# A change to a kernel

A Trainium2 kernel in Tile for eight cores. Each change is traced through the code before it is run; then its result is given, and at the end why.

## The inputs

From the reference program:

~~~python
D_MODEL = 1024
BATCH = 1
SEQ = 512
DEPTH = 1
HEAD_DIM = 64
D_MIX = D_MODEL
NSA_WIDTH = D_MIX // 2
NSA_HEADS = NSA_WIDTH // HEAD_DIM
NSA_KV_HEADS = 2
NSA_GQA = NSA_HEADS // NSA_KV_HEADS
KV_WIDTH = NSA_KV_HEADS * HEAD_DIM
CMP_BLOCK = 32
CMP_STRIDE = 16
CMP_HIDDEN = 2 * HEAD_DIM
SEL_BLOCK = 64
SEL_TOPK = 16
WINDOW = 512
Q_BLOCK = 64
N_BRANCH = 3
RWKV_WIDTH = D_MIX - NSA_WIDTH
RWKV_HEADS = RWKV_WIDTH // HEAD_DIM
DECAY_LORA = 64
AAA_LORA = 64
GATE_LORA = 128
D_FF = 4 * D_MODEL
RMS_EPS = 1e-6
GN_EPS = HEAD_DIM * 1e-5
NEG_BIG = -1e30
FORCED_SCORE = 1e6
NSA_SIZES = (NSA_WIDTH,) + (KV_WIDTH,) * 6 + (NSA_HEADS * N_BRANCH,)
RWKV_SIZES = (RWKV_WIDTH,) * 3 + (DECAY_LORA, AAA_LORA, GATE_LORA)
NSA_COLS = sum(NSA_SIZES)
RWKV_COLS = sum(RWKV_SIZES)
D_IN_PROJ = NSA_COLS + RWKV_COLS
kernel_name = 'hybrid_nsa_rwkv7_layer'
_first_inputs = setup_float32
_narrow_inputs = setup_float32
~~~

The reference program's inputs, by name, type and shape, before any split over the cores:

~~~text
x: bfloat16 [1, 512, 1024]
ln_mix_g: bfloat16 [1, 1024]
w_in: bfloat16 [1, 1024, 3096]
nsa_gate_b: bfloat16 [1, 24]
q_norm_g: bfloat16 [1, 64]
kc_norm_g: bfloat16 [1, 64]
ks_norm_g: bfloat16 [1, 64]
kw_norm_g: bfloat16 [1, 64]
cmp_k_pos: bfloat16 [1, 32, 64]
cmp_k_w1: bfloat16 [1, 2048, 128]
cmp_k_w2: bfloat16 [1, 128, 64]
cmp_v_pos: bfloat16 [1, 32, 64]
cmp_v_w1: bfloat16 [1, 2048, 128]
cmp_v_w2: bfloat16 [1, 128, 64]
rwkv_mu: bfloat16 [1, 1792]
rwkv_w0: bfloat16 [1, 512]
rwkv_w2: bfloat16 [1, 64, 512]
rwkv_a0: bfloat16 [1, 512]
rwkv_a2: bfloat16 [1, 64, 512]
rwkv_g2: bfloat16 [1, 128, 512]
rwkv_k_k: bfloat16 [1, 512]
rwkv_k_a: bfloat16 [1, 512]
rwkv_r_k: bfloat16 [1, 8, 64]
rwkv_lnx_w: bfloat16 [1, 512]
rwkv_lnx_b: bfloat16 [1, 512]
w_out: bfloat16 [1, 1024, 1024]
ln_ffn_g: bfloat16 [1, 1024]
w_ff1: bfloat16 [1, 1024, 4096]
w_ff2: bfloat16 [1, 4096, 1024]
~~~

## The kernel

This version passes the check below. Parts that the changes do not touch are left out, as marked.

~~~python
import numpy as np
import ml_dtypes
import concourse.bass as bass
from concourse import mybir
F32 = mybir.dt.float32
BF = mybir.dt.bfloat16
AF = mybir.ActivationFunctionType
OP = mybir.AluOpType
AX = mybir.AxisListType
T = 512
D = 1024
C1 = -0.5 * float(np.exp(-0.5))
NEG = -1.0e30
EIGHT = ("core_a", "core_b", "hbm")
def input_shard_spec():
    return {
        "nsa_gate_b": (None, EIGHT),
        "rwkv_w0": (None, EIGHT),
        "rwkv_a0": (None, EIGHT),
        "rwkv_w2": (None, None, EIGHT),
        "rwkv_a2": (None, None, EIGHT),
        "rwkv_g2": (None, None, EIGHT),
# ... lines 23 to 59 left out
def kernel(tc, ins, outs):
# ... lines 61 to 75 left out
    ):
        def bank(tag, bufs, dt=F32, p=128, f=512):
            return ps.tile([p, f], dt, name=tag, tag=tag, bufs=bufs)
        def mm(**kw):
            return bank("mm", 4, **kw)
        def cb(**kw):
            return bank("cb", 4, **kw)
        cst = keep.tile([128, 1152], BF, name="cst")
        tab = keep.tile([128, 640], F32, name="tab")
        valid = keep.tile([128, 4, 32], BF, name="valid")
# ... lines 86 to 93 left out
        wo = keep.tile([128, 8, 1024], BF, name="wo")
        f1 = keep.tile([128, 8, 2048], BF, name="f1")
        f2 = keep.tile([128, 16, 1024], BF, name="f2")
        xres = keep.tile([128, 1024], BF, name="xres")
        mine = keep.tile([128, 2, 4, 128], BF, name="mine")
        va = keep.tile([128, 8], F32, name="va")
        vec = keep.tile([128, 46], F32, name="vec")
        eps = keep.tile([128, 4], F32, name="eps")
        zer = keep.tile([128, 128], BF, name="zer")
        nc.gpsimd.memset(zer[:], 0.0)
        onesb = keep.tile([128, 4], BF, name="onesb")
        nc.gpsimd.memset(onesb[:], 1.0)
        onesf = keep.tile([128, 64], F32, name="onesf")
# ... lines 107 to 113 left out
        warm = sb.tile([128, 512], BF, name="warm", tag="sqy")
        nc.gpsimd.memset(warm[:], 0.5)
        xt_ = [pr.tile([128, 1024], BF, name="x", tag="x", bufs=4) for _ in range(4)]
        xd = ins["x"][0].rearrange("(t p) d -> p t d", p=128)
        gbc = pr.tile([128, 1024], BF, name="gbc")
        wi = ins["w_in"][0].rearrange("(k p) c -> p k c", p=128)
        w_lo = pr.tile([128, 8, 128], BF, name="w_lo")
        w_xg = pr.tile([128, 8, 128], BF, name="w_xg")
        w_kq = pr.tile([128, 8, 2, 64], BF, name="w_kq")
        w_vr = pr.tile([128, 8, 2, 64], BF, name="w_vr")
        w_ks = sb.tile([128, 8, 2, 64], BF, name="w_ks")
        w_kv = sb.tile([128, 8, 2, 64], BF, name="w_kv")
        w_tm = sb.tile([128, 8, 131], BF, name="w_tm")
        R0 = 1304
        ra = pr.tile([8, 128], BF, name="ra")
        rb_ = sb.tile([46, 128], BF, name="rb")
# ... lines 130 to 152 left out
        w2d = sb.tile([128, 2, 64], BF, name="w2d")
        nc.gpsimd.dma_start(out=w2d[0:64, 0, :], in_=ins["rwkv_w2"][0])
        nc.gpsimd.dma_start(out=w2d[64:128, 0, :], in_=ins["rwkv_a2"][0])
        g2 = sb.tile([128, 64], BF, name="g2")
# ... lines 157 to 162 left out
        cw1 = sb.tile([128, 2, 16, 128], BF, name="cw1")
        cw2 = sb.tile([128, 2, 64], BF, name="cw2")
# ... lines 165 to 169 left out
        gb = sb.tile([128, 3], BF, name="gb")
# ... lines 171 to 180 left out
        ss = sb.tile([128, 4], F32, name="ss")
        rsd = sb.tile([128, 4], F32, name="rsd")
        xT = sb.tile([128, 8, 512], BF, name="xT")
        junk = pr.tile([128, 1024], BF, name="junk", bufs=1)
        ENG = mybir.EngineType
        b13 = []
        def proj_tiles2(p, parts, toks):
            for o, ws in parts:
                for t in toks:
                    i = t % 2
                    for k in range(8):
                        for p0, w in ws:
                            m = w.shape[-1]
                            nc.tensor.matmul(p[p0 : p0 + m, o + i * 128 : o + i * 128 + 128], lhsT=w[:, k, :], rhs=xT[:, k, t * 128 : t * 128 + 128], start=(k == 0), stop=(k == 7))
        def proj13(hf, toks):
            proj_tiles2(b13[hf], ((0, [(0, w_lo)]), (256, [(0, w_kq[:].rearrange("p k a c -> p k (a c)"))])), toks)
# ... lines 197 to 226 left out
        omu = keep.tile([128, 4], F32, name="omu")
        nc.vector.tensor_scalar(out=omu[:], in0=va[:, 0:4], scalar1=-1.0, scalar2=1.0, op0=OP.mult, op1=OP.add)
        gs = keep.tile([128, 4], F32, name="gs")
# ... lines 230 to 232 left out
        hb = keep.tile([128, 2], F32, name="hb")
# ... lines 234 to 238 left out
        def rdma(**kw):
            i1 = nc.gpsimd.dma_start(**kw)
            tc.add_manual_dep(i1.ins, last_pow.ins.name, nosync(), reason="after the norms")
# ... lines 242 to 251 left out
        for nm, pool in (("z3", pr), ("z4", pr), ("z1", sb), ("z2", sb)):
            zs[nm] = pool.tile([128, 512], F32, name=nm)
        bnd = pr.tile([128, 4], F32, name="bnd")
        def shift_mix(p, n0, n, rows, j, nm, prev=None):
            z = zs[nm][rows]
            nc.scalar.activation(z[:, n0 : n0 + n], p, AF.Identity, scale=omu[rows, j : j + 1])
            nc.vector.scalar_tensor_tensor(out=z[:, n0 + 1 : n0 + n], in0=p[:, 0 : n - 1], scalar=va[rows, j : j + 1], in1=z[:, n0 + 1 : n0 + n], op0=OP.mult, op1=OP.add)
            if prev is not None:
                nc.vector.scalar_tensor_tensor(out=z[:, n0 : n0 + 1], in0=prev, scalar=va[rows, j : j + 1], in1=z[:, n0 : n0 + 1], op0=OP.mult, op1=OP.add)
            return z[:, n0 : n0 + n]
        f32t = lambda nm, p=128, pool=pr: pool.tile([p, 512], F32, name=nm)
        lo = pr.tile([128, 512], BF, name="lo")
        thw, tha, e2, ea = (f32t(n) for n in ("thw", "tha", "e2", "ea"))
        gf, tg_ = tha, zs["z4"]
        sg = sb.tile([128, 512], BF, name="sg")
        ones = pr.tile([128, 256], F32, name="ones")
        nc.gpsimd.memset(ones[:], 1.0)
        Ls = pr.tile([128, 513], F32, name="Ls")
        nc.gpsimd.memset(Ls[:, 0:1], 0.0)
        wst = sb.tile([64, 4], F32, name="wst")
        sqk = pr.tile([128, 512], BF, name="sqk")
        ssk = pr.tile([128, 4], F32, name="ssk")
        rsk = pr.tile([128, 4], F32, name="rsk")
        bk = sb.tile([128, 4, 128], BF, name="bk")
        ar = sb.tile([128, 4, 2, 128], BF, name="ar")
        vb = pr.tile([128, 512], BF, name="vb")
        vt = sb.tile([128, 4, 64], BF, name="vt")
        bkt = sb.tile([128, 4, 128], BF, name="bkt")
        tanhs = []
        c4 = lambda ap: ap.rearrange("p (c t) -> p c t", t=128)
        def window(ap, n):
            return bass.AP(tensor=ap.tensor, offset=ap.offset, ap=[list(ap.ap[0]), [128, 2], [1, n]])
        d1 = pr.tile([128, 4, 129], F32, name="d1")
        qf = sb.tile([128, 512], F32, name="qf")
# ... lines 286 to 304 left out
        def head_a2(hf):
            s = 256 * hf
            cs = slice(2 * hf, 2 * hf + 2)
            psk = cb()
            for i in range(2):
                nc.tensor.matmul(psk[:, i : i + 1], lhsT=sqk[0:64, s + i * 128 : s + i * 128 + 128], rhs=pairones[0:64, 0:1], start=True, stop=True)
            nc.vector.tensor_scalar(out=ssk[:, cs], in0=psk[:, 0:2], scalar1=1e-24, scalar2=None, op0=OP.max)
            nc.gpsimd.tensor_tensor(out=rsk[:, cs], in0=ssk[:, cs], in1=eps[:, 2:4], op=OP.pow)
        prks = {}
        def head_b1(hf):
            s = 256 * hf
            hs = slice(s, s + 256)
            cs = slice(2 * hf, 2 * hf + 2)
            z1 = zs["z1"][:, hs]
            dg = pr.tile([128, 2, 128], F32, name="dg", bufs=2)
            nc.vector.tensor_tensor(out=dg[:], in0=ident.unsqueeze(1).broadcast_to([128, 2, 128]), in1=rsk[:, cs].unsqueeze(2).broadcast_to([128, 2, 128]), op=OP.mult)
            prk = cb()
            nc.tensor.matmul(prk[0:64, 0:256], lhsT=onesf[:], rhs=dg[:].rearrange("p a t -> p (a t)"), start=True, stop=True)
            prks[hf] = prk
        def head_b2(hf):
# ... lines 325 to 329 left out
            nc.vector.tensor_tensor_scan(out=Ls[:, 1 + s : 257 + s], data0=thw[:, hs], data1=ones[:], initial=Ls[:, s : s + 1] if hf else 0.0, op0=OP.add, op1=OP.add)
            mid = c4(Ls[:, 1 + s : 257 + s])[:, :, 63:64]
            nc.vector.tensor_tensor(out=d1[:, cs, :], in0=window(Ls[:, s : s + 257], 129), in1=mid.broadcast_to([128, 2, 129]), op=OP.subtract)
            nc.scalar.activation(e2[:, hs], d1[:, cs, 1:129], AF.Exp, scale=-C1)
# ... lines 334 to 337 left out
            nc.vector.scalar_tensor_tensor(out=z1[0:64], in0=z1[0:64], scalar=va[0:64, 4:5], in1=prk[0:64, 0:256], op0=OP.mult, op1=OP.mult)
            nc.vector.tensor_tensor(out=bk[:, cs], in0=c4(z1), in1=c4(gf[:, hs]), op=OP.mult)
            nc.vector.scalar_tensor_tensor(out=ar[0:64, cs, 0, :], in0=c4(z1[0:64]), scalar=-1.0, in1=c4(ea[0:64, hs]), op0=OP.mult, op1=OP.mult)
            nc.vector.tensor_copy(ar[64:128, cs, 0, :], ar[0:64, cs, 0, :])
        def r_part(hf):
            s = 256 * hf
            hs = slice(s, s + 256)
            cs = slice(2 * hf, 2 * hf + 2)
            z2 = zs["z2"][:, hs]
            nc.vector.tensor_tensor(out=ar[64:128, cs, 1, :], in0=c4(z2[64:128]), in1=c4(ea[64:128, hs]), op=OP.mult)
            nc.scalar.copy(ar[0:64, cs, 1, :], ar[64:128, cs, 1, :])
        i64 = ident[0:64, 0:64]
        v2 = lambda ap: ap.rearrange("p (c a) -> p c a", c=2)
        def evac(dst, src, eng):
            if eng == 0:
                nc.vector.tensor_copy(dst, src)
            else:
                nc.scalar.copy(dst, src)
# ... lines 356 to 358 left out
        def tl(name, *shape):
            tag = {"ee20": "q40", "ee21": "q41", "ee40": "q80", "ee41": "q81", "ee0": "q20", "ee1": "q21", "xa10": "s10", "xa11": "s11", "xa20": "s20", "xa21": "s21", "xa30": "s30", "xa31": "s31"}.get(name, name)
            return md.tile([128, *shape], BF, name=name, tag=tag)
        sqn = {"q2": 0, "q4": 1, "q8": 0, "ee2": 0, "ee4": 1}
        def squares(h, src, name, want=(0, 1)):
            dst = tl(name + str(h.i), 2, 2, 128)
            p = cb()
            for i in range(2):
                for a in want:
                    nc.tensor.matmul(p[:, i * 256 + a * 128 : i * 256 + a * 128 + 128], lhsT=src(i, 1 - a), rhs=src(i, a), start=True, stop=True)
            pv_ = p[:].rearrange("p (c a t) -> p c a t", c=2, a=2)
            if len(want) == 2:
                evac(dst[:], pv_, (sqn[name] + h.i + 1) % 2)
            else:
                evac(dst[:, :, want[0], :], pv_[:, :, want[0], :], (sqn[name] + h.i + 1) % 2)
            return dst
        def apply(h, lhs, rhs, name, add=True):
            dst = tl(name + str(h.i), 2, 128)
            p = cb()
            for i in range(2):
                o = p[:, i * 128 : i * 128 + 128]
                nc.tensor.matmul(o, lhsT=lhs(i), rhs=rhs[:, i], start=True, stop=True)
            pv_ = p[:, 0:256].rearrange("p (c t) -> p c t", c=2)
            if add:
                nc.vector.tensor_tensor(out=dst[:], in0=pv_, in1=rhs[:], op=OP.add)
            else:
                nc.vector.tensor_copy(dst[:], pv_)
            return dst
        def s_pre(h):
            pt = cb()
            for i in range(2):
                c = 2 * h.i + i
                nc.tensor.matmul(pt[:, 128 + i * 128 : 256 + i * 128], lhsT=bk[:, c, :], rhs=ident, start=True, stop=True)
                nc.tensor.matmul(pt[:, i * 64 : i * 64 + 64], lhsT=vb[0:64, c * 128 : c * 128 + 128], rhs=center[0:64, 0:64], start=True, stop=True)
            cs = slice(2 * h.i, 2 * h.i + 2)
            nc.scalar.copy(vt[:, cs], v2(pt[:, 0:128]))
            nc.scalar.copy(bkt[:, cs], v2(pt[:, 128:384]))
        def s_mats(h):
            h.dd, h.oo, h.ak, h.rk, h.rb = (tl(n + str(h.i), 2, k * 128) for n, k in (("dd", 2), ("oo", 1), ("ak", 1), ("rk", 1), ("rb", 1)))
            pA = cb()
            for i in range(2):
                c = 2 * h.i + i
                nc.tensor.matmul(pA[:, i * 128 : i * 128 + 128], lhsT=bk[0:64, c], rhs=ar[0:64, c, 0], start=True, stop=True)
                nc.tensor.matmul(pA[:, 256 + i * 128 : 384 + i * 128], lhsT=ar[0:64, c, 0], rhs=bk[0:64, c], start=True, stop=True)
            nc.vector.tensor_tensor(out=h.dd[:].rearrange("p a (c t) -> p a c t", c=2), in0=pA[:].rearrange("p (a c t) -> p a c t", a=2, c=2), in1=m_dd.rearrange("p (a t) -> p a t", a=2).unsqueeze(2).broadcast_to([128, 2, 2, 128]), op=OP.mult)
            nc.scalar.copy(h.oo[:], v2(pA[:, 256:512]))
            nc.gpsimd.tensor_tensor(out=h.oo[:], in0=h.oo[:], in1=m_off.unsqueeze(1).broadcast_to([128, 2, 128]), op=OP.mult)
        def s_mats2(h):
# ... lines 407 to 411 left out
            raw = md.tile([128, 3, 2, 128], BF, name="raw", bufs=2)
# ... lines 413 to 418 left out
        def s_q2(h):
            h.q2 = squares(h, lambda i, a: h.dd[:, 1 - a, i * 128 : i * 128 + 128], "q2")
            h.s1 = tl("s1" + str(h.i), 2, 128)
            nc.gpsimd.tensor_tensor(out=h.s1[:], in0=v2(h.dd[:, 0]), in1=ident.unsqueeze(1).broadcast_to([128, 2, 128]), op=OP.add)
        def s_xr(h):
            h.xr = tl("xr" + str(h.i), 2, 128)
            p = cb()
            for i in range(2):
                c = 2 * h.i + i
                nc.tensor.matmul(p[:, i * 128 : i * 128 + 64], lhsT=ar[0:64, c, 0], rhs=i64, start=True, stop=True)
                nc.tensor.matmul(p[:, i * 128 + 64 : i * 128 + 128], lhsT=h.ak[:, i], rhs=vt[:, c], start=True, stop=True)
            nc.scalar.copy(h.xr[:], v2(p[:, 0:256]))
        def s_q4(h):
            h.q4 = squares(h, lambda i, a: h.q2[:, i, a], "q4")
            h.s2 = apply(h, lambda i: h.q2[:, i, 0], h.s1, "s2")
        def s_q8(h):
            h.q8 = squares(h, lambda i, a: h.q4[:, i, a], "q8", want=(0,))
            h.s3 = apply(h, lambda i: h.q4[:, i, 0], h.s2, "s3")
        def s_s4(h):
            h.s4 = apply(h, lambda i: h.q8[:, i, 0], h.s3, "s4")
        def s_ee(h):
            h.ee = tl("ee" + str(h.i), 2, 2, 128)
            p = cb()
            for i in range(2):
                nc.tensor.matmul(p[:, i * 256 : i * 256 + 128], lhsT=h.s4[:, i], rhs=h.oo[:, i], start=True, stop=True)
                nc.tensor.matmul(p[:, i * 256 + 128 : i * 256 + 256], lhsT=h.oo[:, i], rhs=h.s4[:, i], start=True, stop=True)
            evac(h.ee[:], p[:].rearrange("p (c a t) -> p c a t", c=2, a=2), h.i)
            h.x1 = apply(h, lambda i: h.s4[:, i], h.xr, "xa1", add=False)
        def s_ee2(h):
            h.ee2 = squares(h, lambda i, a: h.ee[:, i, a], "ee2")
            h.x2 = apply(h, lambda i: h.ee[:, i, 1], h.x1, "xa2")
        def s_ee4(h):
            h.ee4 = squares(h, lambda i, a: h.ee2[:, i, a], "ee4", want=(1,))
            h.x3 = apply(h, lambda i: h.ee2[:, i, 1], h.x2, "xa3")
        def s_xf(h):
            h.xf = apply(h, lambda i: h.ee4[:, i, 1], h.x3, "xa4")
        qt = md.tile([64, 4, 128], BF, name="qt")
        hw = md.tile([64, 3, 64], F32, name="hw")
        gt = md.tile([64, 2, 64], BF, name="gt")
        ms = md.tile([64, 4, 64], BF, name="ms")
        def s_state(h):
            cset = (0, 1) if h.i == 0 else (2,)
            pG = cb()
            for n_, c in enumerate(cset):
                i = c - 2 * h.i
                o = pG[0:64, n_ * 64 : n_ * 64 + 64]
                nc.tensor.matmul(o, lhsT=bkt[:, c, 0:64], rhs=h.xf[:, i, 64:128], start=True, stop=False)
                nc.tensor.matmul(o, lhsT=bkt[:, c, 64:128], rhs=vt[:, c], start=False, stop=True)
                if c > 0:
                    o = pG[0:64, 128:192]
                    nc.tensor.matmul(o, lhsT=h.xf[:, i, 0:64], rhs=bkt[:, c, 0:64], start=True, stop=False)
                    nc.tensor.matmul(o, lhsT=i64, rhs=i64, start=False, stop=True)
            nc.scalar.copy(gt[:, h.i], pG[0:64, 128:192])
            n = len(cset)
            c0 = cset[0]
            nc.vector.tensor_tensor(out=hw[:, c0 : c0 + n], in0=pG[0:64, 0 : n * 64].rearrange("p (c v) -> p c v", c=n), in1=wst[:, c0 : c0 + n].unsqueeze(2).broadcast_to([64, n, 64]), op=OP.mult)
            if h.i == 0:
                nc.vector.tensor_copy(ms[:, 1], hw[:, 0])
            pQ = cb()
            for i in range(2):
                c = 2 * h.i + i
                o = pQ[0:64, i * 128 : i * 128 + 128]
                nc.tensor.matmul(o, lhsT=h.xf[:, i, 0:64], rhs=h.rb[:, i], start=True, stop=False)
                nc.tensor.matmul(o, lhsT=i64, rhs=ar[0:64, c, 1], start=False, stop=True)
            nc.scalar.copy(qt[:, 2 * h.i : 2 * h.i + 2], v2(pQ[0:64, 0:256]))
        def s_state2(h):
            c = 1 + h.i
            pm = cb()
            nc.tensor.matmul(pm[0:64, 0:64], lhsT=gt[:, c - 1], rhs=ms[:, c], start=True, stop=True)
            nc.vector.scalar_tensor_tensor(out=ms[:, c + 1], in0=pm[0:64, 0:64], scalar=wst[:, c : c + 1], in1=hw[:, c], op0=OP.mult, op1=OP.add)
        gg = md.tile([64, 512], F32, name="gg", tag="w_ks")
        gw = md.tile([64, 512], F32, name="gw", tag="gbc")
        rk = md.tile([128, 512], BF, name="rk", tag="vb")
        bv = md.tile([64, 512], F32, name="bv", tag="e2")
        sqy = md.tile([128, 512], BF, name="sqy", tag="sqy")
        rsy = md.tile([64, 512], F32, name="rsy", tag="junk")
        z2 = zs["z2"]
        def s_gate():
            pg = cb()
            nc.tensor.matmul(pg[0:64, :], lhsT=g2[:], rhs=sg[:], start=True, stop=True)
            nc.scalar.copy(gg[:], pg[0:64, :])
            nc.scalar.activation(gw[:], pg[0:64, :], AF.Identity, scale=vec[0:64, 0:1])
            nc.gpsimd.tensor_tensor(out=c4(rk[64:128]), in0=ar[64:128, :, 1, :], in1=bk[64:128], op=OP.mult)
            pb = cb()
            nc.tensor.matmul(pb[0:64, :], lhsT=rkm[64:128], rhs=rk[64:128], start=True, stop=True)
            nc.vector.tensor_tensor(out=bv[:], in0=pb[0:64, :], in1=z2[0:64], op=OP.mult)
            nc.vector.scalar_tensor_tensor(out=bv[:], in0=bv[:], scalar=vec[0:64, 1:2], in1=gg[:], op0=OP.add, op1=OP.mult)
        def s_out(h):
            hs = slice(256 * h.i, 256 * h.i + 256)
            cs = slice(2 * h.i, 2 * h.i + 2)
            pY = cb()
            for i in range(2):
                c = 2 * h.i + i
                o = pY[0:64, i * 128 : i * 128 + 128]
                nc.tensor.matmul(o, lhsT=vt[:, c], rhs=h.rk[:, i], start=True, stop=False)
                nc.tensor.matmul(o, lhsT=h.xf[:, i, 64:128], rhs=h.rb[:, i], start=False, stop=(c == 0))
                if c > 0:
                    nc.tensor.matmul(o, lhsT=ms[:, c], rhs=qt[:, c], start=False, stop=True)
            nc.scalar.activation(sqy[0:64, hs], pY[0:64, 0:256], AF.Square)
            nc.vector.tensor_tensor(out=gw[:, hs], in0=pY[0:64, 0:256], in1=gw[:, hs], op=OP.mult)
        def s_out2(h):
            hs = slice(256 * h.i, 256 * h.i + 256)
            cs = slice(2 * h.i, 2 * h.i + 2)
            pvr = cb()
            nc.tensor.matmul(pvr[0:64, 0:256], lhsT=pairmean[0:64, 0:64], rhs=sqy[0:64, hs], start=True, stop=True)
            rsqrt_into(rsy[:, hs], pvr[0:64, 0:256], eps[0:64, 1:2])
            nc.vector.tensor_tensor(out=rsy[:, hs], in0=rsy[:, hs], in1=gw[:, hs], op=OP.mult)
            nc.vector.tensor_tensor(out=mine[64:128, 0, cs, :], in0=c4(rsy[:, hs]), in1=c4(bv[:, hs]), op=OP.add)
            nc.vector.tensor_copy(mine[64:128, 1, cs, :], mine[64:128, 0, cs, :])
        hv[0].i, hv[1].i = 0, 1
        h0, h1 = hv
        wv = lambda w: w[:].rearrange("p k a c -> p k (a c)")
        fillers = []
        def fill(n):
            for _ in range(n):
                if fillers:
                    fillers.pop(0)()
        def drain_to(mark):
            while mark not in done and fillers:
                fillers.pop(0)()
        done = set()
        late = {}
        def rsqrt_into(dst, src, bias, scale=1.0):
            i1 = nc.scalar.activation(dst, src, AF.Ln, scale=scale, bias=bias)
            tc.add_manual_dep(i1.ins, pre.ins.name, nosync(), reason="table order")
            nc.scalar.activation(dst, dst, AF.Exp, scale=-0.5)
        def add_project(w, after, mark):
            box = []
            def step(k):
                if k == 0:
                    box.append(mm())
                p = box[0]
                nc.tensor.matmul(p[:], lhsT=w[:, k, :], rhs=xT[:, k, :], start=(k == 0), stop=(k == 7))
                if k == 7:
                    late[mark] = lambda: after(p)
                    done.add(mark)
            fillers.extend((lambda k=k: step(k)) for k in range(8))
        kf = sb.tile([128, 512], F32, name="kf", tag="z3")
        kcs = md.tile([128, 2, 8, 34], BF, name="kcs")
        vsw = sb.tile([128, 4, 128], BF, name="vsw")
        gl = sb.tile([128, 4, 3], F32, name="gl")
        def after_ks(p):
            nc.scalar.copy(kf[:], p[:])
        def after_vr(p):
            shift_mix(p[:], 0, 512, slice(0, 128), 1, "z2")
            nc.gpsimd.tensor_copy(vb[0:64, :], zs["z2"][0:64])
        def after_kv(p):
            for j in range(2):
                src = p[64 * j : 64 * j + 64].rearrange("p (n a u) -> p u a n", a=8, u=2)
                nc.scalar.copy(kcs[0:64, j, :, 1:33], src[:, 0])
                nc.vector.tensor_copy(kcs[64:128, j, :, 1:33], src[:, 1])
        def after_xg(p):
            shift_mix(p[:], 0, 512, slice(0, 128), 3, "z4")
            z4 = zs["z4"]
            nc.vector.tensor_scalar(out=z4[:], in0=z4[:], scalar1=-1.0, scalar2=80.0, op0=OP.mult, op1=OP.min)
        def gate_act():
            z4 = zs["z4"]
            i1 = nc.scalar.activation(z4[:], z4[:], AF.Exp)
            tc.add_manual_dep(i1.ins, last_exp[-1].ins.name, nosync(), reason="keep the softmax first")
            nc.scalar.activation(z4[:], z4[:], AF.Ln, bias=1.0)
            nc.scalar.activation(sg[:], z4[:], AF.Exp, scale=-1.0)
# ... lines 580 to 600 left out
        def norm_sq(p, rows, name):
            sq = sb.tile([128, 512], BF, name=name + "_sq", tag={"qn": "lo", "kn": "kn_sq"}[name])
            nc.gpsimd.tensor_tensor(out=sq[rows], in0=p[rows], in1=p[rows], op=OP.mult)
            nrm[name] = sq
        def head_norm(p, rows, gvec, name):
            sq = nrm[name]
            pm_ = mm()
            nc.tensor.matmul(pm_[rows], lhsT=pairmean[rows, rows], rhs=sq[rows], start=True, stop=True)
            rs = sb.tile([128, 512], F32, name=name + "_rs", tag={"qn": "w_kq", "kn": "w_lo"}[name])
            rsqrt_into(rs[rows], pm_[rows], eps[rows, 0:1])
            o = sb.tile([128, 512], BF, name=name)
            nc.vector.scalar_tensor_tensor(out=o[rows], in0=p[rows], scalar=gvec[rows], in1=rs[rows], op0=OP.mult, op1=OP.mult)
            return o
        U = [(3, 0), (3, 1), (2, 0), (2, 1), (1, 0), (1, 1), (0, 0), (0, 1)]
        hy = md.tile([128, 2, 31], F32, name="hy")
        hh = md.tile([128, 2, 31], BF, name="hh")
        vcm = md.tile([32, 64], BF, name="vcm")
        sqc = md.tile([64, 31], BF, name="sqc")
        rsc = md.tile([64, 31], F32, name="rsc")
        kcn = md.tile([64, 32], BF, name="kcn")
        hx = md.tile([128, 2, 31], F32, name="hx")
        hb2 = md.tile([128, 2], F32, name="hb2")
        cbx = {}
        def add_compress():
            def step(j, a0):
                if j == 0 and a0 == 0:
                    cbx["ph"] = mm()
                    nc.tensor.matmul(cbx["ph"][:, 0:66], lhsT=zer[:], rhs=cst[:, 0:66], start=True, stop=False)
                ph = cbx["ph"]
                for a in range(a0, a0 + 4):
                    u = 0 if a < 8 else 1
                    nc.tensor.matmul(ph[:, j * 33 + u : j * 33 + u + 32], lhsT=cw1[:, j, a, :], rhs=kcs[:, j, a % 8, 2 * u : 2 * u + 32], start=False, stop=(j == 1 and a == 15))
            fillers.extend((lambda j=j, a=a: step(j, a)) for j in range(2) for a in range(0, 16, 4))
            fillers.append(lambda: done.add("cmp"))
        def compress_gelu():
            ph = cbx["ph"]
            phv = ph[:, 0:66].rearrange("p (j n) -> p j n", j=2)
            nc.scalar.copy(hb2[:], phv[:, :, 0])
            nc.vector.tensor_tensor(out=hb2[:], in0=phv[:, :, 32], in1=hb2[:], op=OP.add)
            nc.vector.tensor_tensor(out=hx[:], in0=phv[:, :, 1:32], in1=hb2[:].unsqueeze(2).broadcast_to([128, 2, 31]), op=OP.add)
            gelu_c = 2.0 * float(np.sqrt(2.0 / np.pi))
            nc.gpsimd.tensor_tensor(out=hy[:], in0=hx[:], in1=hx[:], op=OP.mult)
            nc.gpsimd.tensor_scalar(out=hy[:], in0=hy[:], scalar1=0.044715, scalar2=1.0, op0=OP.mult, op1=OP.add)
            nc.gpsimd.tensor_tensor(out=hy[:], in0=hy[:], in1=hx[:], op=OP.mult)
            nc.gpsimd.tensor_scalar(out=hy[:], in0=hy[:], scalar1=-60.0 / gelu_c, scalar2=None, op0=OP.max)
        def compress_gelu2():
            gelu_c = 2.0 * float(np.sqrt(2.0 / np.pi))
            i1 = nc.scalar.activation(hy[:], hy[:], AF.Exp, scale=-gelu_c)
            tc.add_manual_dep(i1.ins, last_exp[-1].ins.name, nosync(), reason="keep the softmax first")
            nc.vector.tensor_scalar(out=hy[:], in0=hy[:], scalar1=1.0, scalar2=None, op0=OP.add)
            nc.vector.reciprocal(hy[:], hy[:])
            nc.vector.tensor_tensor(out=hh[:], in0=hx[:], in1=hy[:], op=OP.mult)
        def compress_b():
            ph = cbx["ph"]
            pk, pk2 = ph[:, 128:256], ph[:, 256:320]
            nc.tensor.matmul(pk[0:64, 0:31], lhsT=cw2[:, 0], rhs=hh[:, 0], start=True, stop=True)
            nc.tensor.matmul(pk[0:31, 64:128], lhsT=hh[:, 1], rhs=cw2[:, 1], start=True, stop=True)
            nc.scalar.copy(vcm[0:31], pk[0:31, 64:128])
            nc.scalar.activation(sqc[:], pk[0:64, 0:31], AF.Square)
        def compress_c():
            ph = cbx["ph"]
            pk, pk2 = ph[:, 128:256], ph[:, 256:320]
            nc.tensor.matmul(pk2[0:64, 0:31], lhsT=pairmean[0:64, 0:64], rhs=sqc[:], start=True, stop=True)
            rsqrt_into(rsc[:], pk2[0:64, 0:31], eps[0:64, 0:1])
            nc.gpsimd.memset(kcn[:], 0.0)
            nc.vector.scalar_tensor_tensor(out=kcn[:, 0:31], in0=pk[0:64, 0:31], scalar=vec[0:64, 5:6], in1=rsc[:], op0=OP.mult, op1=OP.mult)
        den = md.tile([128, 4, 3], F32, name="den")
        wg = md.tile([128, 4, 3], F32, name="wg")
        pOs = []
        def get_pO():
            if not pOs:
                pOs.append(mm())
                nc.tensor.matmul(pOs[0][:], lhsT=zer[:], rhs=cst[:, 0:512], start=True, stop=False)
            return pOs[0]
        def busy(n, stop=False):
            nc.tensor.matmul(get_pO()[64:128, 0:n], lhsT=zer[:, 0:64], rhs=cst[:, 0:n], start=False, stop=stop)
        pes = {}
        last_exp = []
        def unit_a(t, b):
            n = 128 * (t + 1)
            h0 = b * 64
            pS = mm()
            nc.tensor.matmul(pS[:, 0:n], lhsT=qn[h0 : h0 + 64, t * 128 : t * 128 + 128], rhs=kn[h0 : h0 + 64, 0:n], start=True, stop=True)
            sS = md.tile([128, 512], F32, name="sS", tag="x", bufs=4)
            nm = md.tile([128, 1], F32, name="nm", bufs=4)
            nc.vector.tensor_tensor_reduce(out=sS[:, 0:n], in0=pS[:, 0:n], in1=tab[:, 512 - n : 512], scale=-1.0, scalar=3.0e38, op0=OP.add, op1=OP.min, accum_out=nm[:])
            pe = md.tile([128, 512], BF, name="pe", bufs=4)
            wc = wg[:, t, b + 1 : b + 2]
            i1 = nc.scalar.activation(pe[:, 0:n], sS[:, 0:n], AF.Exp, scale=-1.0, bias=nm[:], accum_out=den[:, t, b + 1 : b + 2])
            last_exp.append(i1)
            nc.vector.tensor_tensor(out=wc, in0=den[:, t, b + 1 : b + 2], in1=gl[:, t, b + 1 : b + 2], op=OP.mult)
            nc.vector.reciprocal(wc, wc)
            nc.vector.tensor_scalar(out=pe[:, 0:n], in0=pe[:, 0:n], scalar1=wc, scalar2=None, op0=OP.mult)
            pes[(t, b)] = pe
        def unit_b(t, b):
            pe = pes[(t, b)]
            n = 128 * (t + 1)
            h0 = b * 64
            pT = cb(dt=BF, f=1024)
            for j in range(t + 1):
                nc.tensor.transpose(pT[:, j * 128 : j * 128 + 128], pe[:, j * 128 : j * 128 + 128], ident)
            pTs = md.tile([128, 512], BF, name="pTs", bufs=3)
            evac(pTs[:, 0:n], pT[:, 0:n], 1 - b)
            pes[(t, b)] = pTs
        def unit_c(t, b):
            h0 = b * 64
            pTs = pes[(t, b)]
            pO = get_pO()
            for j in range(t + 1):
                nc.tensor.matmul(pO[0:64, t * 128 : t * 128 + 128], lhsT=vsw[:, j, h0 : h0 + 64], rhs=pTs[:, j * 128 : j * 128 + 128], start=False, stop=((t, b) == U[-1]))
        def cmp_attn():
            psc = cb()
            for t in range(4):
                nc.tensor.matmul(psc[:, t * 32 : t * 32 + 32], lhsT=qn[0:64, t * 128 : t * 128 + 128], rhs=kcn[:], start=True, stop=True)
            sc = md.tile([128, 4, 32], F32, name="sc")
            mx = md.tile([128, 4], F32, name="mx")
            for t in range(4):
                nc.vector.tensor_tensor_reduce(out=sc[:, t, :], in0=psc[:, t * 32 : t * 32 + 32], in1=tab[:, 512 + t * 32 : 544 + t * 32], scale=-1.0, scalar=3.0e38, op0=OP.add, op1=OP.min, accum_out=mx[:, t : t + 1])
            for t in range(4):
                nc.scalar.activation(sc[:, t, 0:31], sc[:, t, 0:31], AF.Exp, scale=-1.0, bias=mx[:, t : t + 1], accum_out=den[:, t, 0:1])
            nc.vector.tensor_tensor(out=wg[:, :, 0], in0=den[:, :, 0], in1=gl[:, :, 0], op=OP.mult)
            nc.vector.reciprocal(wg[:, :, 0], wg[:, :, 0])
            nc.vector.tensor_tensor(out=sc[:, :, 0:31], in0=sc[:, :, 0:31], in1=valid[:, :, 0:31], op=OP.mult)
            pc = md.tile([128, 4, 32], BF, name="pc")
            nc.vector.tensor_tensor(out=pc[:, :, 0:31], in0=sc[:, :, 0:31], in1=wg[:, :, 0:1].broadcast_to([128, 4, 31]), op=OP.mult)
            cbx["pc"] = pc
        def cmp_attn2():
            pc = cbx["pc"]
            pct = cb(dt=BF, f=1024)
            for t in range(4):
                nc.tensor.transpose(pct[0:31, t * 128 : t * 128 + 128], pc[:, t, 0:31], ident)
            pcs = md.tile([128, 512], BF, name="pcs", tag="sqk")
            nc.scalar.copy(pcs[0:31], pct[0:31, 0:512])
            cbx["pcs"] = pcs
        def cmp_attn3():
            pcs = cbx["pcs"]
            pO = get_pO()
            for t in range(4):
                nc.tensor.matmul(pO[0:64, t * 128 : t * 128 + 128], lhsT=vcm[0:31], rhs=pcs[0:31, t * 128 : t * 128 + 128], start=False, stop=False)
        pipe = [("a", 0), ("a", 1), ("a", 2)]
        for u in range(8):
            pipe.append(("b", u))
            if u + 3 < 8:
                pipe.append(("a", u + 3))
            pipe.append(("c", u))
        def att(n=1):
            for _ in range(n):
                if pipe:
                    k, u = pipe.pop(0)
                    {"a": unit_a, "b": unit_b, "c": unit_c}[k](*U[u])
        pe_region = tc.manual_schedule(engines={ENG.PE})
        pe_region.__enter__()
        upper, full = slice(64, 128), slice(0, 128)
        head_a(0)
        add_project(wv(w_ks), after_ks, "ks")
        add_project(wv(w_vr), after_vr, "vr")
        add_project(wv(w_kv), after_kv, "kv")
        add_values()
        fill(4)
        head_a2(0)
        fill(2)
        head_a(1)
        fill(3)
        head_b1(0)
        head_b2(0)
        fill(2)
        head_a2(1)
        pre = nc.scalar.preload_act_table_set("natural_log_exp_and_others")
        for ti in tanhs:
            tc.add_manual_dep(pre.ins, ti.ins.name, nosync(), reason="table order")
        fill(5)
        head_b1(1)
        head_b2(1)
        late["ks"]()
        for hf in range(2):
            nc.scalar.copy(qf[64:128, 256 * hf : 256 * hf + 256], b13[hf][64:128, 256:512])
        s_mats(h0)
        norm_sq(kf, full, "kn")
        norm_sq(qf, upper, "qn")
        late["vr"]()
        fill(4)
        s_q2(h0)
        fill(2)
        pv = mm(dt=BF, f=64)
        nc.tensor.transpose(pv[:, 0:46], rb_[:], ident[0:46, 0:46])
        nc.scalar.copy(vec[:], pv[:, 0:46])
        pv4 = vec[:, 14:46].rearrange("p (j u a) -> p u j a", j=2, u=2)
        nc.gpsimd.tensor_copy(kcs[:, :, :, 0], pv4[:, 0])
        nc.gpsimd.tensor_copy(kcs[:, :, :, 33], pv4[:, 1])
        gq = keep.tile([128, 1], F32, name="gq")
        nc.gpsimd.tensor_scalar(out=gq[:], in0=vec[:, 3:4], scalar1=0.125, scalar2=None, op0=OP.mult)
        rkm = keep.tile([128, 64], BF, name="rkm")
        nc.gpsimd.tensor_copy(rkm[:], vec[:, 2:3].broadcast_to([128, 64]))
        s_mats(h1)
        fill(2)
        kn = head_norm(kf, full, vec[:, 4:5], "kn")
        r_part(0)
        r_part(1)
        s_q4(h0)
        fill(2)
        drain_to("kv")
        late["kv"]()
        s_q2(h1)
        qn = head_norm(qf, upper, gq[:, 0:1], "qn")
        nc.gpsimd.tensor_copy(qn[0:64], qn[64:128])
        fill(2)
        s_pre(h0)
        s_q8(h0)
        fill(3)
        s_q4(h1)
        fill(3)
        s_mats2(h0)
        drain_to('vals')
        att()
        add_compress()
        add_project(w_xg[:], after_xg, "xg")
        s_s4(h0)
        fill(4)
        s_q8(h1)
        att()
        s_pre(h1)
        drain_to("cmp")
        compress_gelu()
        s_xr(h0)
        s_mats2(h1)
        s_ee(h0)
        fill(2)
        att()
        s_s4(h1)
        s_xr(h1)
        fill(2)
        compress_gelu2()
        att()
        s_ee2(h0)
        fill(2)
        att()
        drain_to("xg")
        s_ee(h1)
        late["xg"]()
        att(2)
        s_ee4(h0)
        att(2)
        gate_act()
        s_ee2(h1)
        compress_b()
        att(2)
        s_xf(h0)
        compress_c()
        att(2)
        for c in range(3):
            a, b = Ls[0:64, c * 128 + 64 : c * 128 + 65], Ls[0:64, c * 128 + 192 : c * 128 + 193]
            nc.vector.tensor_tensor(out=wst[:, c : c + 1], in0=b, in1=a, op=OP.subtract)
        nc.scalar.activation(wst[:, 0:3], wst[:, 0:3], AF.Exp, scale=C1)
        s_ee4(h1)
        att()
        s_state(h0)
        cmp_attn()
        att()
        s_xf(h1)
        s_state2(h0)
        att()
        s_gate()
        s_state(h1)
        att()
        cmp_attn2()
        att(2)
        s_out(h0)
        s_state2(h1)
        att(2)
        s_out(h1)
        cmp_attn3()
        s_out2(h0)
        att(2)
        s_out2(h1)
        att(22)
        busy(512, True)
        pO = pOs[0]
        nc.scalar.copy(mine[0:64, 0], c4(pO[0:64, :]))
        nc.vector.tensor_copy(mine[0:64, 1], c4(pO[0:64, :]))
        front_cm.__exit__(None, None, None)
        with tc.sbuf_pool(name="late", bufs=1, reuse_waits="tile") as lt:
            yr = lt.tile([128, 8, 128], BF, name="yr")
            with tc.collective(replica_groups=G8, shared_outs=[yr[:]], sems=1) as cc:
                (recv,) = cc.sems
                n = cc.remote_dma_broadcast_einops(yr[:], mine[:].rearrange("p a b t -> p (a b) t"), remote_sem=recv, rearrange="R p S f -> S p R f")
                cc.wait_inc(recv, n, acquire=[yr[:]])
            x1t = lt.tile([128, 8, 128], BF, name="x1t")
            x1b = lt.tile([128, 8, 128], BF, name="x1b")
            sqx = lt.tile([128, 8, 128], BF, name="sqx")
            x1h = lt.tile([128, 1024], F32, name="x1h")
            sx = lt.tile([128, 4], F32, name="sx")
            hid = lt.tile([128, 16, 128], BF, name="hid")
            pws = tc.manual_schedule(engines={ENG.DVE})
            pws.__enter__()
            px = [mm(), mm()]
            for h in range(2):
                for m in range(4):
                    ms_ = slice((4 * h + m) * 128, (4 * h + m) * 128 + 128)
                    nc.tensor.matmul(px[h][:, m * 128 : m * 128 + 128], lhsT=xres[:, ms_], rhs=ident, start=(m == 0), stop=False)
            pwm = cb()
            for _ in range(7):
                nc.tensor.matmul(pwm[:], lhsT=cst[:, 0:128], rhs=cst[:, 0:512], start=True, stop=True)
            for h in range(2):
                p = px[h]
                for m in range(4):
                    ms_ = slice((4 * h + m) * 128, (4 * h + m) * 128 + 128)
                    for r in range(8):
                        nc.tensor.matmul(p[:, m * 128 : m * 128 + 128], lhsT=wo[:, r, ms_], rhs=yr[:, r, :], start=False, stop=(r == 7 and m == 3))
                m4 = slice(4 * h, 4 * h + 4)
                nc.vector.tensor_tensor(out=x1t[:, m4], in0=c4(p[:]), in1=vec[:, 6 + 4 * h : 10 + 4 * h].unsqueeze(2).broadcast_to([128, 4, 128]), op=OP.mult)
                nc.scalar.copy(x1b[:, m4], c4(p[:]))
                nc.scalar.activation(sqx[:, m4], c4(p[:]), AF.Square)
            def ff1_mm(p, m4, m, k, start, stop):
                c0 = (m4 * 4 + m) * 128
                nc.tensor.matmul(p[:, m * 128 : m * 128 + 128], lhsT=f1[:, k, c0 : c0 + 128], rhs=x1t[:, k, :], start=start, stop=stop)
            def ff1_act(p, m4):
                rl = lt.tile([128, 512], F32, name="rl", bufs=2)
                nc.scalar.activation(rl[:], p[:], AF.Relu)
                nc.vector.tensor_tensor(out=hid[:, m4 * 4 : m4 * 4 + 4, :], in0=c4(rl[:]), in1=c4(p[:]), op=OP.mult)
            pf = [mm(), mm()]
            for k0 in (0, 4):
                for m4 in range(2):
                    for k in range(k0, k0 + 4):
                        for m in range(4):
                            ff1_mm(pf[m4], m4, m, k, k == 0 and m == 0, k == 7 and m == 3)
                    if k0 == 4:
                        ff1_act(pf[m4], m4)
            pt = cb(dt=BF, f=1024)
            for k in range(8):
                nc.tensor.transpose(pt[:, k * 128 : k * 128 + 128], x1b[:, k, :], ident)
            nc.scalar.mul(x1h[:], pt[:], 0.5)
            pss = cb()
            for k in range(8):
                nc.tensor.matmul(pss[:, 0:1], lhsT=sqx[:, k, :], rhs=onesb[:, 0:1], start=(k == 0), stop=(k == 7))
            nc.vector.tensor_scalar(out=sx[:, 1:2], in0=pss[:, 0:1], scalar1=1.0 / D, scalar2=1e-6, op0=OP.mult, op1=OP.add)
            nc.vector.reciprocal(sx[:, 2:3], sx[:, 1:2])
            for m4 in range(2, 4):
                p = mm()
                for m in range(4):
                    for k in range(8):
                        ff1_mm(p, m4, m, k, k == 0, k == 7)
                ff1_act(p, m4)
            cols = [0, 384, 640, 896, 1024]
            NP = len(cols) - 1
            outv = out[0].rearrange("(g p) d -> p g d", p=128)
            pend = []
            def finish_piece(h, every):
                W = cols[h + 1] - cols[h]
                fin = lt.tile([128, 4, W], BF, name=f"fin{h}")
                ev = every[:].rearrange("p (a g) f -> p g a f", a=2)
                nc.vector.tensor_tensor(out=fin[:], in0=ev[:, :, 0, :], in1=ev[:, :, 1, :], op=OP.add)
                nc.sync.dma_start(out=outv[:, :, cols[h] : cols[h + 1]], in_=fin[:])
            parts, everys = [], []
            for h in range(NP):
                W = cols[h + 1] - cols[h]
                parts.append(lt.tile([128, W], BF, name=f"part{h}"))
                everys.append(lt.tile([128, 8, W], BF, name=f"every{h}"))
            with tc.collective(replica_groups=G8, shared_outs=[t[:] for t in everys], sems=NP) as cc:
                for h in range(NP):
                    p = mm()
                    hs = slice(cols[h], cols[h + 1])
                    W = cols[h + 1] - cols[h]
                    part, every = parts[h], everys[h]
                    for k in range(16):
                        nc.tensor.matmul(p[:, 0:W], lhsT=hid[:, k, :], rhs=f2[:, k, hs], start=(k == 0), stop=(k == 15))
                    if h == 2:
                        pend.pop(0)()
                    nc.vector.scalar_tensor_tensor(out=part[:], in0=p[:, 0:W], scalar=sx[:, 2:3], in1=x1h[:, hs], op0=OP.mult, op1=OP.add)
                    n = cc.remote_dma_broadcast_einops(every[:], part[:], remote_sem=cc.sems[h], repeat="R p f -> S p R f")
                    cc.wait_inc(cc.sems[h], n, acquire=[every[:]])
                    pend.append(lambda h=h, every=every: finish_piece(h, every))
                for f in pend:
                    f()
            pws.__exit__(None, None, None)
            pe_region.__exit__(None, None, None)
~~~

## The check

Each version is built for the chip and then run in the instruction-level simulator with its race detector on. The run must end, and the outputs must be finite and agree with the reference within bounds. A version can fail by a data race, a semaphore race, a deadlock, NaN or inf, wrong values, a read of memory that it has not written, or a refusal by the build. The simulator fills memory that was never written with NaN and refuses most reads of bytes that still belong to an earlier tile. Tile gives a tile its slot at its first write; tiles of one tag take their slots in the order in which the code first writes them, while other ready work may be reordered; a deadlock over slots is found when the kernel is built.

## Change 1, to the kernel above

~~~diff
--- before.py
+++ after.py
@@ -859,18 +859,18 @@
         s_xf(h1)
         s_state2(h0)
         att()
-        s_gate()
         s_state(h1)
-        att()
         cmp_attn2()
-        att(2)
+        att()
         s_out(h0)
         s_state2(h1)
+        s_gate()
+        att()
+        s_out(h1)
         att(2)
-        s_out(h1)
+        s_out2(h0)
         cmp_attn3()
-        s_out2(h0)
-        att(2)
+        att()
         s_out2(h1)
         att(22)
         busy(512, True)
~~~

### Trace

1. The diff has one hunk in the tail of the schedule, and it changes only call order.
 - `s_gate()` leaves its place before `s_state(h1)` and now follows `s_out(h0)` and `s_state2(h1)`. It touches two `cb` banks (`pg`, `pb`), `gg` (tag "w_ks"), `gw` (tag "gbc"), `rk` (tag "vb") and `bv` (tag "e2").
 - `cmp_attn2()` follows `s_state(h1)` directly; the `att` counts become 1, 1, 2, 1, 22.
 - `s_out2(h0)` now precedes `cmp_attn3()`. No shape, index or semaphore changes.

2. Pipe counts. `pipe` holds 3 + 8 + 5 + 8 = 24 entries. Calls of `att` before the hunk total 15 at the one after `cmp_attn()`, then 16 after `s_state2(h0)`. The old text went to 17, 19, 21, 23, 24; the new one goes to 17, 18, 20, 21, and `att(22)` empties the last three. Entries 19 to 24 are b5, c5, b6, c6, b7, c7. Does `cmp_attn3` fall after the `stop` in c7, which is `(t, b) == U[-1]`? It runs after entry 20 (c5), so c6 and c7 still follow, and `busy(512, True)` ends the bank. `get_pO` opened the bank at c0 with the `zer` matmul. This closes.

3. `cmp_attn2` reads `cbx["pc"]`, set in `cmp_attn()` earlier; `pcs` is written before `cmp_attn3` reads it, and `vcm` is written in `compress_b`. This closes with `nc.scalar.copy(pcs[0:31], pct[0:31, 0:512])`.

4. `s_state(h1)` needs `h1.xf`, from `s_xf(h1)` above it, and `wst`, `bkt`, `vt`, none of which `s_gate` writes. `s_state2(h1)` reads `gt[:, 1]`, `ms[:, 2]` and `hw[:, 2]`: `s_state(h1)` writes `gt[:, 1]` and `hw[:, 2]`, `s_state2(h0)` writes `ms[:, 2]`. Order is kept.

5. `s_out(h0)`, with `hs` = 0:256, takes `pY` = `cb()`, runs c = 0 (two matmuls) and c = 1 (three), using `h.rk`, `h.rb`, `h.xf`, `ms[:, 1]`, `qt[:, 1]`, all written earlier or, for `h.rk`/`h.rb`, allocated in `s_mats` and filled in the partly omitted `s_mats2`. Its last line is `nc.vector.tensor_tensor(out=gw[:, hs], in0=pY[0:64, 0:256], in1=gw[:, hs], op=OP.mult)`. This instruction reads `gw[:, 0:256]` as `in1`.

6. Who writes `gw` before that read? The printed writers are `nc.scalar.activation(gw[:], pg[0:64, :], AF.Identity, scale=vec[0:64, 0:1])` in `s_gate` and the product line itself. `gw` is declared `md.tile([64, 512], F32, name="gw", tag="gbc")`, which writes nothing. In the new order `s_gate()` is called after `s_out(h0)`. Could scheduling move the activation ahead? Dependencies follow trace order: the earlier read and write of `gw[:, 0:256]` make the later activation wait. So the read meets no written `gw`.

7. What are those bytes? A tile takes its slot at its first write, which is now the product itself, reading its own output. The tag names the earlier `gbc` tile ([128, 1024] BF, 2048 bytes a partition, equal to 512 F32). The bytes therefore still belong to that tile or were never written under `gw`. The simulator refuses the former. Either is a read of memory not yet written by this tile, met at `s_out(h0)`.

8. Is a second fault behind it? `s_gate` then overwrites all of `gw[:]`, 0:512, so the half-0 product with `pY` is lost, and `s_out2(h0)` would multiply `rsy` by the bare gate. Values would be wrong even if the read went through. `s_out(h1)` comes after `s_gate`, so its `gw[:, 256:512]` is sound.

9. `s_out2(h0)` reads `bv`, `sqy` and `gw`; `bv` is written by `s_gate` before it. `rk` takes the "vb" tag after `s_pre` read `vb`. PSUM: `pg` and `pb` are two `cb` tiles among four, each evacuated by `gg`, `gw` and `bv` lines that need no later PE work. No cycle appears.

10. Weighing: the read of `gw` in `s_out(h0)` is certain on every schedule and met first; the overwritten product in step 8 comes later. The forecast is a refused read of unwritten or foreign bytes at that product.

Verdict before the run: it reads memory that it has not written, or goes out of bounds (chance of passing: 2 in 100).

### Result

The version read memory that it had not written, or went out of bounds.

~~~text
concourse.bass_interp.WorkerFailure: Worker process crashed during simulation: 1 (exit code 1), 2 (exit code 1), 3 (exit code 1), 4 (exit code 1), 5 (exit code 1), 6 (exit code 1), 7 (exit code 1), 8 (exit code 1)
Worker 1 raised RuntimeError: Attempt to read data for sbuf tensor gw_396 (id: 76) accessed memory that's potentially conflicting with
- gbc_131 (line 118, id: 25)
(The other workers' errors are in this exception's `raised`, and on stderr.)
~~~

## Trying a fix

Steps 6 and 7 already found this fault: the tensor gw_396 (id 76) of the message is the `in1=gw[:, hs]` that they follow in `s_out(h0)`, and gbc_131 (line 118, id 25) is the earlier tile of tag "gbc" whose bytes it meets.

~~~diff
--- before.py
+++ after.py
@@ -863,7 +863,7 @@
         cmp_attn2()
         att()
+        s_gate()
         s_out(h0)
         s_state2(h1)
-        s_gate()
         att()
         s_out(h1)
~~~

With `s_gate()` ahead of `s_out(h0)`, the activation writes all of `gw` before either product, and no later write destroys half 0. The gate still follows `s_state(h1)` and `cmp_attn2()`. Its inputs `sg`, `z2`, `ar` and `bk` are ready. The `cb` banks `pg` and `pb` are evacuated without later PE work. The pipe still reaches 20 entries before `cmp_attn3()`, leaving c6 and c7 to follow. Only an unseen slot cycle remains as a small risk. Chance of passing: 94 in 100.

The patched version passed the check.

The run confirms that `gw` is filled before both products and that no second fault stopped this version; it was not run on a chip. The patch cures the fault. It gives up the gate's place after `s_out(h0)` and `s_state2(h1)`, though the gate still follows `s_state(h1)` and `cmp_attn2()`. By the code, moving only the `pg` matmul and its `gw` activation ahead of `s_out(h0)` would do too; that was not run.

## Why change 1 failed

The deciding rule is that a tile's declaration writes nothing, and most reads of bytes that still belong to an earlier tile are refused, this one among them; it comes from the stated check. Before the change, `s_gate()` stood ahead of `s_out(h0)`, so the activation wrote the tile before the product read it.

A chip would be harmed by the code's own order (not run): the product would use stale bytes, then `s_gate` would overwrite all 512 columns, losing half 0's `pY` factor and leaving only the gate scaled by `vec[0:64, 0:1]` for `s_out2(h0)`.

The trace in hindsight. The forecast was right, and by the true cause; steps 5 to 7 decided it. Step 7's "or were never written under `gw`" left two cases; the message shows that it was the first, bytes that still belong to the `gbc` tile.

Step 8's second fault, the lost `pY` product, is sound by the code but was masked by the refusal; the patched version does not have it, because `s_gate()` again comes first.

The counts in step 2 hold: 24 entries, 16 before the first changed `att`, then 17, 18, 20, 21, and c5 as entry 20. Step 5 rested on the partly left-out `s_mats2` for `h.rk` and `h.rb`, which the finding does not need.

To carry over. When a call is moved later among others that share a tile, find the first instruction that touches each tile it writes; if that is a product that updates the tile in place, it reads the tile before anything has written it.
